# A change to a kernel

A Trainium2 kernel in raw Bass. Each change is traced through the code before it is run; then its result is given, and at the end why.

## The inputs

From the reference program:

~~~python
D_MODEL = 1024
BATCH = 1
SEQ = 512
DEPTH = 1
CHUNK = 64
LEFT_CHUNKS = 8
BAND = LEFT_CHUNKS + 1
EPS = 1e-5
D_FF = 2816
SSD_HEADS = 16
SSD_HEAD_DIM = 64
SSD_INNER = SSD_HEADS * SSD_HEAD_DIM
SSD_GROUPS = 2
SSD_STATE = 128
CONV_WIDTH = 4
CONV_DIM = SSD_INNER + 2 * SSD_GROUPS * SSD_STATE
ATT_HEADS = 8
ATT_HEAD_DIM = 64
ATT_INNER = ATT_HEADS * ATT_HEAD_DIM
MAX_REL = 256
MIX_WIDTH = SSD_INNER + ATT_INNER
PROJ_DIM = SSD_INNER + CONV_DIM + SSD_HEADS + 3 * ATT_INNER
DEPTH_2 = 2
PLE_DIM = 256
N_A_LAYERS = DEPTH_2 // 2
N_B_LAYERS = DEPTH_2 - N_A_LAYERS
GDN_HEADS = 8
GDN_HEAD_DIM = 128
GDN_WIDTH = GDN_HEADS * GDN_HEAD_DIM
GDN_CHUNK = 64
SB_HEADS = 8
SB_HEAD_DIM = 128
SB_WIDTH = SB_HEADS * SB_HEAD_DIM
SB_BLOCK = 128
FFN_HIDDEN = -(-8 * D_MODEL // (3 * 256)) * 256
EPS_2 = 1e-6
_drawn_inputs = setup_inputs
def setup_inputs(seed=0):
    out = dict(first_inputs(seed))
    for name, value in second_inputs(seed + 1).items():
        if name != "x":
            out[name + "_2"] = value
    return out
def setup_inputs(seed=0):
    import zlib
    import numpy as np
    out = dict(_drawn_inputs(seed))
    spreads = {}
    factors = {'ffn1_norm': 3.893,
     'ssd_norm': 3.308,
     'rel_bias': 8.0,
     'ffn2_norm': 6.852,
     'ln_mix_2': 3.123,
     'ln_ffn_2': 3.433,
     'ln_ple_2': 8.0,
     'gdn_norm_2': 5.903,
     'kv_norm_2': 5.655,
     'k_norm_2': 8.0,
     'sb_q_norm_2': 8.0}
    for name, (base, spread) in spreads.items():
        noise = np.random.default_rng([zlib.crc32(name.encode()), seed]).standard_normal(out[name].shape)
        drawn = base * np.exp(spread * noise) if base else spread * noise
        out[name] = __import__('jax').numpy.asarray(drawn.astype(out[name].dtype))
    for name, factor in factors.items():
        out[name] = (out[name] * factor).astype(out[name].dtype)
    return out
~~~

## The kernel

This version passes the check below. Parts that the changes do not touch are left out, as marked.

~~~python
from contextlib import ExitStack, contextmanager
import numpy as np
import concourse.bass as bass
from concourse import mybir
F32, F32R = mybir.dt.float32, mybir.dt.float32r
ALU, ACT, AX = mybir.AluOpType, mybir.ActivationFunctionType, mybir.AxisListType
P = 128
T = 512
NB = T // P
# ... lines 10 to 17 stand in the diff
ATT_HEADS, ATT_DIM = 8, 64
REL = 256
GDN_HEADS = 8
EPS_1, EPS_2 = 1e-5, 1e-6
UNIT = 8 * P
W_SLOTS, RAW_SLOTS = 4, 2
AHEAD = 3
# ... lines 25 to 27 left out
    plan, at = {}, 0
# ... lines 29 to 41 left out
    tiles = [s == r, s >= 0, r >= s, r > s, -(s >= r).astype(np.float32), -np.ones((P, P))]
# ... lines 43 to 45 left out
class Walk:
    def __init__(self):
        self.unit = 0
        self.bank = 0
        self.group = 0
        self.prev_bank = 0
        self.squares = 0
        self.tiles = 0
        self.sums = 0
        self.norms = 0
        self.mids = 0
        self.gated = 0
        self.hups = 0
        self.plo = 0
        self.batches = 0
        self.squared = 0
        self.ffn = 0
    def column_layer(self, count):
        at = (self.unit, self.bank, self.group)
        self.prev_bank = self.bank
        self.unit += count
# ... lines 67 to 72 stand in the diff
        self.unit += units
        self.bank += 4
        self.group ^= 1
        self.squares += 1
        return at
def each(eng, count, body, first=0, begin=0):
    at, end = begin + first, begin + count
    for u in range(begin, at):
        body(0, u)
    laps = (end - at) // 4
# ... lines 83 to 87 left out
    for u in range(at, end):
# ... lines 89 to 95 left out
FFN_UNITS = sum(2 * n + 2 * (n // 2) for n in HALVES)
AT_MIXER1 = FFN_UNITS
AT_MIXER2 = 2 * FFN_UNITS + 33 + 12
GATE_UNIT, OUT_UNIT = 25, 33
FILLS = ((("gate", 0), ("gate", 1), ("gate", 2)), (("gate", 3), ("gate", 4), ("gate", 5)),
# ... lines 101 to 115 stand in the diff
def unit_order(count):
    def place_of(item):
        return GATE_UNIT + item[1] if item[0] == "gate" else OUT_UNIT + 4 * item[1] + item[2]
    mixer2 = [24] + list(range(24)) + [place_of(item) for pair in FILLS + (TAIL2,) for item in pair]
    assert sorted(mixer2) == list(range(41))
    mixer1 = list(range(9)) + list(range(29, 33)) + list(range(17, 21)) + list(range(9, 17)) + list(range(21, 29))
    mixer1 += [33, 34, 39, 40] + list(range(35, 39)) + list(range(41, 45))
    assert sorted(mixer1) == list(range(45))
    mixer3 = list(range(8)) + list(range(16, 24)) + list(range(8, 16))
# ... lines 125 to 130 stand in the diff
    return order
class Chain:
    def __init__(self, eng, sem):
        self.eng, self.sem, self.n, self.turn = eng, sem, 0, 0
    def step(self, ins):
# ... lines 136 to 143 left out
    def loop(self, count, per):
# ... lines 145 to 148 left out
        assert self.n - start == per, (self.n - start, per)
        self.turn, self.n = 0, start + count * per
def build(nc, units, x_t, p_t, vectors, constants, rel_table, out_t):
# ... lines 152 to 154 left out
    def place(name, at, shape, dtype=F32):
# ... lines 156 to 158 left out
    with ExitStack() as ctx:
# ... lines 160 to 162 left out
        w_hi = place("w_hi", 8 * KB, [P, W_SLOTS, UNIT], F32R)
        w_lo = place("w_lo", 24 * KB, [P, W_SLOTS, UNIT], F32R)
        h = place("h", 40 * KB, [P, DK, T])
        x_hi = place("x_hi", 56 * KB, [P, DK, T], F32R)
        x_lo = place("x_lo", 72 * KB, [P, DK, T], F32R)
        mid_hi = place("mid_hi", 88 * KB, [P, 12, T], F32R)
        mid_lo = place("mid_lo", 112 * KB, [P, 12, T], F32R)
        rstd = place("rstd", 136 * KB, [P, T])
# ... lines 171 to 177 left out
        M = 152 * KB
        mask = {name: const[:, i, :] for i, name in enumerate(MASKS)}
        ident, ones = mask["ident"], mask["ones"]
        ff_gate = place("ff_gate", M, [P, 2, T])
        ff_up = place("ff_up", M + 4 * KB, [P, 2, T])
        p_f = place("p_f", M + 48 * KB, [P, 2, T])
# ... lines 184 to 255 left out
        ps = ctx.enter_context(nc.psum_tensor("ps", [P, 8, T], F32))
# ... lines 257 to 261 left out
        s_wlo = sem("w_lo_ready")
        s_used = sem("units_used")
        s_bank = sem("square_result_ready")
        s_free = sem("banks_free")
# ... lines 266 to 268 left out
        s_xlo = sem("x_lo_ready")
        s_msum = sem("sum_over_features_ready")
        s_lnv = sem("log_variance_ready")
        s_rstd = sem("rstd_ready")
        s_act1 = sem("gate_activated")
        s_prod = sem("gated_ready")
        s_mhi = sem("mid_hi_ready")
        s_mlo = sem("mid_lo_ready")
# ... lines 277 to 279 left out
        s_p = sem("p_loaded")
        s_phi = sem("p_hi_ready")
        s_plo = sem("p_lo_ready")
# ... lines 283 to 294 left out
        s_prd = sem("strassen_products_ready")
        s_sv = sem("strassen_steps")
        N_UNITS = units.shape[0]
        NREAL = N_UNITS - 4
        def pe_norm_sum(pe, w, bank):
            if w.norms == 0:
                pe.wait_ge(s_const2, 16)
            pe.wait_ge(s_sum, 8 * (w.norms + 1))
            nc.tensor.matmul(ps[:, bank, :], ones, sum_sq[:, :], start=True, stop=True).then_inc(s_msum, 1)
        def pe_column_layer(pe, w, count, after_first=None, x_hi=x_hi, x_lo=x_lo, sum_after=0):
            n0, b0, g = w.column_layer(count)
            def body(i, j):
                u, slot = i * 4 + j, (n0 + j) % W_SLOTS
                pe.wait_ge(s_wlo, n0 + u + 1)
                pe.wait_ge(s_free, b0 + u + 1)
                for k in range(DK):
                    if j == 0:
                        pe.wait_ge(s_xlo, w.tiles - DK + k + 1)
                    hi, lo = w_hi[:, slot, k * P:(k + 1) * P], w_lo[:, slot, k * P:(k + 1) * P]
# ... lines 314 to 321 left out
        def pe_square_half(pe, w, tiles, rhs, ready):
            n0, b0, g, prev, _ = w.square_layer(tiles // 2)
            for kp in range(tiles // 2):
                slot = (n0 + kp) % W_SLOTS
# ... lines 326 to 328 left out
                for k2 in range(2):
# ... lines 330 to 332 left out
                    for m in range(4):
                        at = k2 * T + m * P
                        hi, lo = w_hi[:, slot, at:at + P], w_lo[:, slot, at:at + P]
# ... lines 336 to 342 left out
        def wait_square(eng, layer, units_, m):
            n0, _, _, _, squares = layer
# ... lines 345 to 348 left out
        def act_round(act, i, n):
            act.wait_ge(s_w[n % RAW_SLOTS], i * 32 + 16 * (n // RAW_SLOTS + 1))
            if n >= W_SLOTS:
                act.wait_ge(s_used, i * 4 + (n + 1 - W_SLOTS))
            begin = T if n - 1 in S_GATES else 0
            nc.scalar.activation(w_hi[:, n % W_SLOTS, begin:], raw[:, n % RAW_SLOTS, begin:], ACT.Copy).then_inc(s_whi, 1)
            if begin:
                x = S_OF[n]
                for part in range(2):
                    act.wait_ge(s_tsum, 4 * x + 3 + part)
                    nc.scalar.activation(t_hi[x % 2][:, 2 * part:2 * part + 2, :], t_sum[x % 2][part][:, :, :], ACT.Copy).then_inc(s_thi, 1)
        def act_ahead(act, n0, i, j):
            act_round(act, i, n0 + j + AHEAD)
        def act_prep(act, w, tiles, gain, ready, squares=True, x_hi=x_hi):
            c = COL[gain][0] if gain else None
            for m in tiles:
                ready(m)
                if gain == "final_mix" and m == 0:
                    act.wait_ge(s_begun, 2)
                if gain:
                    nc.scalar.activation(x_hi[:, m, :], h[:, m, :], ACT.Copy, scale=vec[:, c + m:c + m + 1]).then_inc(s_xhi, 1)
                    w.tiles += 1
                if squares:
                    if w.sums >= 2:
                        act.wait_ge(s_sum, w.sums - 1)
                    nc.scalar.activation(sq[:, m % 2, :], h[:, m, :], ACT.Square).then_inc(s_sq, 1)
                    w.sums += 1
                if gain == "final_mix":
                    if m >= 2:
                        act.wait_ge(s_sum2, m - 1)
                    f = COL["final_norm"][0] + m
                    nc.scalar.activation(sq2[:, m % 2, :], h[:, m, :], ACT.Square, scale=vec[:, f:f + 1]).then_inc(s_sq2, 1)
        def dve_prep(dve, w, tiles, gain, squares=True, x_hi=x_hi, x_lo=x_lo):
            for m in tiles:
                if gain:
                    c = COL[gain][0] + m
                    dve.wait_ge(s_xhi, w.tiles + 1)
                    nc.vector.scalar_tensor_tensor(out=x_lo[:, m, :], in0=h[:, m, :], scalar=vec[:, c:c + 1],
                                                   in1=x_hi[:, m, :].bitcast(F32), op0=ALU.mult, op1=ALU.subtract).then_inc(s_xlo, 1)
                    w.tiles += 1
                if squares:
# ... lines 390 to 392 left out
                    else:
                        dve.wait_ge(s_sum, w.sums)
                        nc.vector.tensor_tensor(sum_sq[:, :], sum_sq[:, :], sq[:, m % 2, :], ALU.add).then_inc(s_sum, 1)
                    w.sums += 1
                if gain == "final_mix":
# ... lines 398 to 400 left out
                    else:
                        dve.wait_ge(s_sum2, m)
                        nc.vector.tensor_tensor(sum2[:, :], sum2[:, :], sq2[:, m % 2, :], ALU.add).then_inc(s_sum2, 1)
        def act_rstd(act, w, bank, eps):
            act.wait_ge(s_msum, w.norms + 1)
            nc.scalar.activation(rstd[:, :], ps[:, bank, :], ACT.Ln, bias=eps, scale=1.0 / D).then_inc(s_lnv, 1)
# ... lines 407 to 414 stand in the diff
                    cols = slice((at + k) * P, (at + k + 1) * P)
                    hi, lo = w_hi[:, slot, cols], w_lo[:, slot, cols]
                    m_hi, m_lo = moving(k)
                    nc.tensor.matmul(out, hi, m_hi, start=(start and k == 0), stop=False, skip_group_check=True)
                    nc.tensor.matmul(out, hi, m_lo, start=False, stop=False, skip_group_check=True)
                    last = nc.tensor.matmul(out, lo, m_hi, start=False, stop=(k == 3), skip_group_check=True)
                last.then_inc(done, 1)
            def sum_product(out, i, moving, start):
                for k in range(4):
                    cols = slice(k * P, (k + 1) * P)
                    hi, lo = t_hi[r][:, i, cols], t_lo[r][i // 2][:, i % 2, cols]
                    m_hi, m_lo = moving(k)
                    nc.tensor.matmul(out, hi, m_hi, start=(start and k == 0), stop=False, skip_group_check=True)
                    nc.tensor.matmul(out, hi, m_lo, start=False, stop=False, skip_group_check=True)
                    last = nc.tensor.matmul(out, lo, m_hi, start=False, stop=(k == 3), skip_group_check=True)
                last.then_inc(s_prd, 1)
            def plain(k0, begin):
                return lambda k: (x_hi[:, k0 + k, begin:begin + HT], x_lo[:, k0 + k, begin:begin + HT])
# ... lines 433 to 446 stand in the diff
            sum_product(b, 2, summed(2), False)
            product(a, gate, 4, plain(4, 0), False, s_used)
            pe.wait_ge(s_sv, 7 * x + 3)
            sum_product(b, 3, plain(4, HT), False)
# ... lines 451 to 489 stand in the diff
            for k in range(4):
                nc.scalar.activation(x_part[:, 2 * k, :], h[:, k, 0:HT], ACT.Copy, scale=vec[:, c + k:c + k + 1]).then_inc(s_xpart, 1)
                nc.scalar.activation(x_part[:, 2 * k + 1, :], h[:, 4 + k, HT:T], ACT.Copy, scale=vec[:, c + 4 + k:c + 5 + k]).then_inc(s_xpart, 1)
        def act_x_sum(act, w, i):
                act.wait_ge(s_xsum, 15 * w.ffn + 9 + 2 * i + 2)
# ... lines 495 to 546 stand in the diff
            gate, up = raw[:, n % RAW_SLOTS, :], raw[:, (n + 1) % RAW_SLOTS, :]
            t1, t2 = t_sum[r][0][:, 0, :], t_sum[r][0][:, 1, :]
            t3, t4 = t_sum[r][1][:, 0, :], t_sum[r][1][:, 1, :]
            for unit in (n, n + 1):
                dve.wait_ge(s_w[unit % RAW_SLOTS], 16 * (unit // RAW_SLOTS + 1))
            if x >= 2:
                dve.wait_ge(s_used, S_GATES[x - 2] + 2)
            nc.vector.tensor_tensor(t1, up[:, 0:T], gate[:, 0:T], ALU.subtract).then_inc(s_tsum, 1)
            nc.vector.tensor_tensor(t3, up[:, 0:T], up[:, T:2 * T], ALU.subtract).then_inc(s_tsum, 1)
            dve.wait_ge(s_tsum, 4 * x + 1)
            nc.vector.tensor_tensor(t2, up[:, T:2 * T], t1, ALU.subtract).then_inc(s_tsum, 1)
            dve.wait_ge(s_tsum, 4 * x + 3)
            nc.vector.tensor_tensor(t4, gate[:, T:2 * T], t2, ALU.subtract).then_inc(s_tsum, 1)
        def dve_x_sums(dve, w, own, part):
            c, f = COL[own][0], w.ffn
            if part == 0:
                for k in range(4):
                    dve.wait_ge(s_xpart, 10 * f + 2 * k + 2)
                    gain = vec[:, c + k:c + k + 1]
                    nc.vector.scalar_tensor_tensor(out=sx_sum[:, k, 0, :], in0=h[:, k, HT:T], scalar=gain, in1=x_part[:, 2 * k + 1, :],
                                                   op0=ALU.mult, op1=ALU.add).then_inc(s_xsum, 1)
                    nc.vector.scalar_tensor_tensor(out=sx_sum[:, k, 2, :], in0=h[:, k, HT:T], scalar=gain, in1=x_part[:, 2 * k, :],
                                                   op0=ALU.mult, op1=ALU.subtract).then_inc(s_xsum, 1)
            else:
                dve.wait_ge(s_xsum, 15 * f + 8)
                nc.vector.tensor_tensor(sx_sum[:, :, 1, :], sx_sum[:, :, 0, :], x_part[:, 0:8:2, :], ALU.subtract).then_inc(s_xsum, 1)
                dve.wait_ge(s_xsum, 15 * f + 9)
                for k in range(4):
                    nc.vector.scalar_tensor_tensor(out=sx_sum[:, k, 3, :], in0=h[:, 4 + k, 0:HT], scalar=vec[:, c + 4 + k:c + 5 + k],
                                                   in1=sx_sum[:, k, 1, :], op0=ALU.mult, op1=ALU.subtract).then_inc(s_xsum, 1)
        def dve_x_sums_lo(dve, w, i):
            dve.wait_ge(s_xpart, 10 * w.ffn + 8 + i + 1)
            nc.vector.tensor_tensor(sx_lo[:, 2 * i:2 * i + 2, :, :].rearrange("p a b t -> p (a b t)"),
# ... lines 580 to 672 stand in the diff
            for m in range(4):
                wait_square(dve, layer, units_, m)
                t = 4 * side + m
                nc.vector.scalar_tensor_tensor(out=h[:, t, :], in0=ps[:, 4 * layer[2] + m, :], scalar=scale, in1=h[:, t, :],
                                               op0=ALU.mult, op1=ALU.add).then_inc(s_free, 1)
                if prep and m:
                    dve_prep(dve, w, [t - 1], gain)
            if prep:
                dve_prep(dve, w, [4 * side + 3], gain)
# ... lines 682 to 731 left out
        PAIR = {p_: n_ for n_, p_ in enumerate(pairs())}
# ... lines 733 to 735 left out
        def score_bank(ib):
            bank, at = ((1, 3 * P), (2, 0), (1, 0), (0, 0))[ib]
# ... lines 738 to 740 left out
        def pe_mixer1(pe, w):
            w.tiles += DK
            n0, b0, g = w.column_layer(9)
# ... lines 744 to 746 left out
            def column_unit(unit, bank):
                slot = unit % W_SLOTS
                pe.wait_ge(s_wlo, unit + 1)
                for k in range(DK):
                    if unit == n0:
                        pe.wait_ge(s_xlo, w.tiles - DK + k + 1)
                    hi, lo = w_hi[:, slot, k * P:(k + 1) * P], w_lo[:, slot, k * P:(k + 1) * P]
# ... lines 754 to 777 left out
            def values(p):
# ... lines 779 to 783 left out
                for a in range(NB):
                    first = PAIR[a, a]
# ... lines 786 to 1298 left out
        N_QKV = 25
# ... lines 1300 to 1354 left out
        LEVEL, MOVED, SETUP, SPARE = (1, 2), (3, 0), (4, 5), (6, 7)
# ... lines 1356 to 1359 left out
        SUM_BANK = (4, 5, 6, 7)
# ... lines 1361 to 1852 left out
                nc.vector.tensor_tensor(wide(gw["at"][j]), ps[:, SETUP[j], :], wide(gw["dm"][j]), ALU.mult).then_inc(s_gin, 1)
# ... lines 1854 to 2429 left out
        def dve_mixer3(dve, w, ch, gain):
            n0, b0, g = w.column_layer(16)
# ... lines 2432 to 2462 left out
            layer = w.square_layer(4)
# ... lines 2464 to 2524 left out
            for side in range(2):
                layer = w.square_layer(2)
# ... lines 2527 to 2538 left out
        def _(sp):
# ... lines 2540 to 2550 left out
            sp.wait_ge(s_wlo, 1)
            load(0, 2)
            sp.dma_start(const[:, :, :], constants[:, :, :]).then_inc(s_const2, 16)
            order = unit_order(N_UNITS)
            for n in range(3, N_UNITS):
                sp.wait_ge(s_wlo, n - 1)
                if n - 2 in S_OF:
                    sp.wait_ge(s_tsum, 4 * S_OF[n - 2] + 4)
# ... lines 2559 to 2565 left out
        def _(pool):
            w = Walk()
            pool_at = [0]
            def split_to(end):
                for n in range(pool_at[0], end):
                    begin = T if n - 1 in S_GATES else 0
                    pool.wait_ge(s_whi, n + 1)
                    nc.gpsimd.tensor_tensor(w_lo[:, n % W_SLOTS, begin:], raw[:, n % RAW_SLOTS, begin:], w_hi[:, n % W_SLOTS, begin:].bitcast(F32),
                                            ALU.subtract).then_inc(s_wlo, 1)
                    if begin:
                        x = S_OF[n]
                        for part in range(2):
                            pool.wait_ge(s_tsum, 4 * x + 4)
                            pool.wait_ge(s_thi, 2 * x + part + 1)
                            nc.gpsimd.tensor_tensor(t_lo[x % 2][part][:, :, :], t_sum[x % 2][part][:, :, :],
# ... lines 2581 to 2590 stand in the diff
            pool_mixer2(pool, w, split_to)
            ffn_walk()
            split_to(NREAL + AHEAD)
        @block.tensor
        def _(pe):
            w = Walk()
            pe.wait_ge(s_begun, 1)
            for _ in range(4):
                nc.tensor.matmul(ps[:, 7, :], p_f[:, 0, 0:P], p_f[:, 0, :], start=True, stop=True)
# ... lines 2600 to 2608 left out
            assert w.unit == NREAL, (w.unit, NREAL)
        @block.scalar
        def _(act):
# ... lines 2612 to 2614 left out
            act_prep(act, w, range(4), "ffn1_norm", lambda m: act.wait_ge(s_x[m // 2], 16), squares=False)
            act_round(act, 0, 1)
            act_prep(act, w, range(4, 8), "ffn1_norm", lambda m: act.wait_ge(s_x[m // 2], 16), squares=False)
# ... lines 2618 to 2629 left out
        def _(dve):
# ... lines 2631 to 2665 left out
        parts, at = [], 0
        for tiles in HALVES:
# ... lines 2668 to 2694 left out
        at, n = COL[name]
# ... lines 2696 to 2723 left out
~~~

## The check

Each version is built for the chip and then run in the instruction-level simulator with its race detector on. The run must end, and the outputs must be finite and agree with the reference within bounds. A version can fail by a data race, a semaphore race, a deadlock, NaN or inf, wrong values, a read of memory that it has not written, or a refusal by the build. The simulator fills memory that was never written with NaN and refuses most reads of bytes that still belong to an earlier tile.

## Change 1, to the kernel above

~~~diff
--- before.py
+++ after.py
@@ -10,8 +10,11 @@
 D = 1024
 DK = D // P
 D_FF = 2816
-HALVES = (6, 6, 6, 4)
-STRASSEN = (((4,), (0, 2, 4), (0, 2, 4), (0, 2)),) + (((3, 5), (0, 2, 4), (0, 2, 4), (0, 2)),) * 3
+HALVES = (2,) * 9 + (4,)
+TILES = sum(HALVES)
+MIDS = 6
+FIRST = (5, 3, 3, 3)
+STRASSEN = tuple(range(f, TILES - 1) for f in FIRST)
 HT = T // 2
 CONV = 4
 SSD_HEADS, SSD_DIM = 16, 64
@@ -67,6 +70,13 @@
         self.bank += count
         self.group ^= 1
         return at
+    def ffn_layers(self):
+        at = (self.unit, self.bank, self.group, self.squares)
+        for tiles in HALVES:
+            self.column_layer(2 * tiles)
+            self.square_layer(tiles // 2)
+            self.square_layer(tiles // 2)
+        return at
     def square_layer(self, units):
         at = (self.unit, self.bank, self.group, self.prev_bank, self.squares)
         self.prev_bank = self.bank
@@ -101,15 +111,45 @@
          (("out", 0, 0), ("out", 1, 0), ("gate", 6)), (("gate", 7), ("out", 0, 1), ("out", 1, 1)))
 AT_MIXER3 = AT_MIXER2 + 41 + FFN_UNITS + 10
 FFN_AT = (0, AT_MIXER1 + 45, AT_MIXER2 + 41, AT_MIXER3 + 32)
-def strassen_units():
-    gates = []
-    for start, layers in zip(FFN_AT, STRASSEN):
-        n = start
-        for tiles, picked in zip(HALVES, layers):
-            gates += [n + 2 * t for t in picked]
-            n += 3 * tiles
-    return gates
-S_GATES = strassen_units()
+def ffn_steps():
+    last = len(HALVES) - 1
+    steps, unit, free = [], 0, 0
+    def tile(t):
+        nonlocal unit, free
+        steps.append(("tile", t, 0, unit, free))
+        unit, free = unit + 2, free + 2
+    def down(c, side):
+        nonlocal unit, free
+        steps.append(("down", c, side, unit, free))
+        unit, free = unit + HALVES[c] // 2, free + 4
+    tile(0)
+    tile(1)
+    for c in range(last):
+        for side in range(2):
+            tile(2 * c + 2 + side)
+            down(c, side)
+    for t in range(2 * last + 2, TILES):
+        tile(t)
+    down(last, 0)
+    down(last, 1)
+    assert unit == FFN_UNITS
+    return steps
+FFN_STEPS = ffn_steps()
+TILE_UNIT = {t: unit for kind, t, _, unit, _ in FFN_STEPS if kind == "tile"}
+TILE_FREE = {t: free for kind, t, _, _, free in FFN_STEPS if kind == "tile"}
+def ffn_order():
+    starts = [sum(HALVES[:c]) for c in range(len(HALVES))]
+    order = []
+    for kind, x, side, _, _ in FFN_STEPS:
+        if kind == "tile":
+            c = max(c for c, start in enumerate(starts) if start <= x)
+            order += [3 * starts[c] + 2 * (x - starts[c]) + n for n in range(2)]
+        else:
+            order += [3 * starts[x] + 2 * HALVES[x] + side * (HALVES[x] // 2) + kp for kp in range(HALVES[x] // 2)]
+    assert sorted(order) == list(range(FFN_UNITS))
+    return order
+S_GATES = [start + TILE_UNIT[t] for start, picked in zip(FFN_AT, STRASSEN) for t in picked]
+FIRST_OF = [sum(len(picked) for picked in STRASSEN[:f]) for f in range(4)]
 S_OF = {n + side: x for x, n in enumerate(S_GATES) for side in range(2)}
 SB_FILLS = ((("v", 0), ("v", 1)), (("v", 2), ("v", 3)), (("out", 0, 0), ("out", 1, 0)), (("out", 0, 1), ("out", 1, 1)))
 TAIL2 = (("out", 0, 2), ("out", 1, 2), ("out", 0, 3), ("out", 1, 3))
@@ -125,6 +165,8 @@
     mixer3 += [24 + 4 * side + kp for kp in range(4) for side in range(2)]
     assert sorted(mixer3) == list(range(32))
     order = list(range(count))
+    for start in FFN_AT:
+        order[start:start + FFN_UNITS] = [start + n for n in ffn_order()]
     order[AT_MIXER3:AT_MIXER3 + 32] = [AT_MIXER3 + n for n in mixer3]
     order[AT_MIXER1:AT_MIXER1 + 45] = [AT_MIXER1 + n for n in mixer1]
     order[AT_MIXER2:AT_MIXER2 + 41] = [AT_MIXER2 + n for n in mixer2]
@@ -407,8 +449,10 @@
             act.wait_ge(s_lnv, w.norms + 1)
             nc.scalar.activation(rstd[:, :], rstd[:, :], ACT.Exp, scale=-0.5).then_inc(s_rstd, 1)
             w.norms += 1
-        def pe_strassen(pe, w, x, n, need, lent, g, pair, first):
-            a, b, c = ps[:, 4 * g + 2 * pair, 0:HT], ps[:, 4 * g + 2 * pair + 1, 0:HT], ps[:, 4 * (g ^ 1) + 2 + pair, 0:HT]
+        def up_bank(g, t):
+            return 4 * g + 2 * (1 - t % 2) + 1
+        def pe_strassen(pe, w, x, n, gate_free, second_free, up_free, g, pair, lent_bank, first):
+            a, b, c = ps[:, 4 * g + 2 * pair, 0:HT], ps[:, 4 * g + 2 * pair + 1, 0:HT], ps[:, lent_bank, 0:HT]
             gate, up, r = n % W_SLOTS, (n + 1) % W_SLOTS, x % 2
             def product(out, slot, at, moving, start, done):
                 for k in range(4):
@@ -433,14 +477,14 @@
             def summed(i):
                 return lambda k: (sx_hi[k // 2][:, k % 2, i, :], sx_lo[:, k, i, :])
             pe.wait_ge(s_wlo, n + 1)
-            pe.wait_ge(s_free, need)
+            pe.wait_ge(s_free, gate_free)
             product(a, gate, 0, plain(0, 0), True, s_prd)
             pe.wait_ge(s_tlo, 2 * x + 1)
-            pe.wait_ge(s_free, need + 1)
+            pe.wait_ge(s_free, second_free)
             if first:
                 pe.wait_ge(s_xsum, 15 * w.ffn + 15)
             sum_product(b, 1, summed(1), True)
-            pe.wait_ge(s_free, lent)
+            pe.wait_ge(s_free, up_free)
             sum_product(c, 0, summed(0), True)
             pe.wait_ge(s_tlo, 2 * x + 2)
             pe.wait_ge(s_sv, 7 * x + 2)
@@ -451,39 +495,71 @@
             pe.wait_ge(s_wlo, n + 2)
             pe.wait_ge(s_sv, 7 * x + 4)
             product(c, up, 4, summed(3), False, s_used)
+        def pe_ffn_tile(pe, w, n0, b0, g, t, picked, sum_after):
+            n, pair = n0 + TILE_UNIT[t], t % 2
+            gate_free = b0 + 4 + TILE_FREE[t - 2] + 1 if t >= 2 else b0 + 2 * t + 1
+            if t - 1 in picked:
+                second_free = b0 + 4 + TILE_FREE[t - 1] + 2
+            else:
+                second_free = b0 + 4 + TILE_FREE[t - 2] + 2 if t >= 2 else b0 + 2 * t + 2
+            if t in picked:
+                up_free = b0 + 4 + TILE_FREE[t - 1] + (1 if t - 1 in picked else 2)
+                pe_strassen(pe, w, S_OF[n], n, gate_free, second_free, up_free, g, pair, up_bank(g, t), S_OF[n] == FIRST_OF[w.ffn])
+                return
+            for u in range(2):
+                slot = (n + u) % W_SLOTS
+                pe.wait_ge(s_wlo, n + u + 1)
+                pe.wait_ge(s_free, second_free if u else gate_free)
+                for k in range(DK):
+                    if t == 0 and u == 0:
+                        pe.wait_ge(s_xlo, w.tiles - DK + k + 1)
+                    hi, lo = w_hi[:, slot, k * P:(k + 1) * P], w_lo[:, slot, k * P:(k + 1) * P]
+                    out = ps[:, 4 * g + 2 * pair + u, :]
+                    nc.tensor.matmul(out, hi, x_hi[:, k, :], start=(k == 0), stop=False)
+                    nc.tensor.matmul(out, hi, x_lo[:, k, :], start=False, stop=False)
+                    last = nc.tensor.matmul(out, lo, x_hi[:, k, :], start=False, stop=(k == DK - 1))
+                last.then_inc(s_used, 1)
+                if 2 * t + u == sum_after:
+                    pe_norm_sum(pe, w, 4 * (g ^ 1))
+                    w.norms += 1
+        def pe_ffn_down(pe, w, n, b0, group, c, free, by_row):
+            tiles, first = HALVES[c], sum(HALVES[:c])
+            items = [(k, m) for k in range(tiles) for m in range(4)]
+            if by_row:
+                items = [(k, m) for m in range(4) for k in range(tiles)]
+            pe.wait_ge(s_free, b0 + 4 + free)
+            for k, m in items:
+                if k % 2 == 0 and m == 0:
+                    pe.wait_ge(s_wlo, n + k // 2 + 1)
+                if m == 0:
+                    pe.wait_ge(s_mlo, w.mids + first + k + 1)
+                slot, at, mid = (n + k // 2) % W_SLOTS, k % 2 * T + m * P, (first + k) % MIDS
+                hi, lo = w_hi[:, slot, at:at + P], w_lo[:, slot, at:at + P]
+                out = ps[:, 4 * group + m, :]
+                nc.tensor.matmul(out, hi, mid_hi[:, mid, :], start=(k == 0), stop=False)
+                nc.tensor.matmul(out, hi, mid_lo[:, mid, :], start=False, stop=False)
+                last = nc.tensor.matmul(out, lo, mid_hi[:, mid, :], start=False, stop=(k == tiles - 1))
+                if k == tiles - 1 and m < 3:
+                    last.then_inc(s_bank, 1)
+                if k % 2 == 1 and m == 3:
+                    last.then_inc(s_used, 1)
         def pe_ffn(pe, w, sum_after=0):
-            for half, tiles in enumerate(HALVES):
-                if half == 0:
-                    w.tiles += DK
-                n0, b0, g = w.column_layer(2 * tiles)
-                picked = STRASSEN[w.ffn][half]
-                for t in range(tiles):
-                    if t in picked:
-                        pe_strassen(pe, w, S_OF[n0 + 2 * t], n0 + 2 * t, b0 + 2 * t + 1, b0 + max(2 * t + 2, 4), g, t % 2,
-                                    half == 0 and t == picked[0])
-                        continue
-                    for u in (2 * t, 2 * t + 1):
-                        slot = (n0 + u) % W_SLOTS
-                        pe.wait_ge(s_wlo, n0 + u + 1)
-                        pe.wait_ge(s_free, b0 + u + 1)
-                        for k in range(DK):
-                            if half == 0 and u == 0:
-                                pe.wait_ge(s_xlo, w.tiles - DK + k + 1)
-                            hi, lo = w_hi[:, slot, k * P:(k + 1) * P], w_lo[:, slot, k * P:(k + 1) * P]
-                            out = ps[:, 4 * g + u % 4, :]
-                            nc.tensor.matmul(out, hi, x_hi[:, k, :], start=(k == 0), stop=False)
-                            nc.tensor.matmul(out, hi, x_lo[:, k, :], start=False, stop=False)
-                            last = nc.tensor.matmul(out, lo, x_hi[:, k, :], start=False, stop=(k == DK - 1))
-                        last.then_inc(s_used, 1)
-                        if half == 0 and u == sum_after:
-                            pe_norm_sum(pe, w, 4 * (g ^ 1))
-                            w.norms += 1
-                mids = w.mids
-                pe.wait_ge(s_free, b0 + 2 * picked[-1] + 6)
-                for side in range(2):
-                    pe_square_half(pe, w, tiles, lambda k: (mid_hi[:, k, :], mid_lo[:, k, :]),
-                                   lambda k: pe.wait_ge(s_mlo, mids + k + 1))
-                w.mids += tiles
+            w.tiles += DK
+            picked = STRASSEN[w.ffn]
+            n0, b0, g, _ = w.ffn_layers()
+            downs = [free for kind, _, _, _, free in FFN_STEPS if kind == "down"]
+            for kind, x, side, unit, free in FFN_STEPS:
+                if kind == "tile":
+                    pe_ffn_tile(pe, w, n0, b0, g, x, picked, sum_after)
+                    continue
+                at = downs.index(free)
+                if x < len(HALVES) - 1:
+                    pe_ffn_down(pe, w, n0 + unit, b0, g ^ 1, x, downs[at - 1] + 4 if at else 0, True)
+                elif side == 0:
+                    pe_ffn_down(pe, w, n0 + unit, b0, g, x, free, False)
+                else:
+                    pe_ffn_down(pe, w, n0 + unit, b0, g ^ 1, x, downs[at - 2] + 4, True)
+            w.mids += TILES
             w.ffn += 1
         def act_x_parts(act, w, own):
             c = COL[own][0]
@@ -495,52 +571,56 @@
                 nc.scalar.activation(sx_hi[i][:, :, :, :].rearrange("p a b t -> p (a b t)"),
                                      sx_sum[:, 2 * i:2 * i + 2, :, :].rearrange("p a b t -> p (a b t)"), ACT.Copy).then_inc(s_xpart, 1)
         def act_ffn(act, w, eps, own, gain, load_p=None, late=False):
-            if not late:
+            picked = STRASSEN[w.ffn]
+            n0, b0, g, _ = w.ffn_layers()
+            rounded = [n0 + AHEAD]
+            def round_to(end):
+                for n in range(rounded[0], n0 + end):
+                    act_round(act, 0, n)
+                rounded[0] = max(rounded[0], n0 + end)
+            if late:
+                round_to(AHEAD + 2)
+                act_rstd(act, w, 4 * (g ^ 1), eps)
+                round_to(AHEAD + 3)
+            else:
+                round_to(AHEAD + 1)
                 act_x_parts(act, w, own)
-            for half, tiles in enumerate(HALVES):
-                n0, b0, g = w.column_layer(2 * tiles)
-                picked = STRASSEN[w.ffn][half]
-                ahead = 0
-                if half == 0:
-                    ahead = 2
-                    if late:
-                        act_ahead(act, n0, 0, 0)
-                        act_ahead(act, n0, 0, 1)
-                        act_rstd(act, w, 4 * (g ^ 1), eps)
+                act_rstd(act, w, 4 * (g ^ 1), eps)
+                round_to(AHEAD + 3)
+                act_x_sum(act, w, 0)
+                act_x_sum(act, w, 1)
+            if load_p is not None:
+                act.dma_start(p_f[:, :, :], p_t[load_p].rearrange("(k p) t -> p k t", p=P)).then_inc(s_p, 16)
+            for kind, x, side, unit, free in FFN_STEPS:
+                if kind == "tile":
+                    pair = x % 2
+                    round_to(unit + 2 + AHEAD)
+                    act.wait_ge(s_free, b0 + 4 + free + 1)
+                    nc.scalar.activation(ff_gate[:, pair, :], ff_gate[:, pair, :], ACT.Silu).then_inc(s_act1, 1)
+                    act.wait_ge(s_prod, w.gated + x + 1)
+                    product = ps[:, up_bank(g, x), :] if x in picked else ff_up[:, pair, :]
+                    nc.scalar.activation(mid_hi[:, x % MIDS, :], product, ACT.Copy).then_inc(s_mhi, 1)
+                    if late and x == 0:
                         act_x_parts(act, w, own)
-                    else:
-                        act_rstd(act, w, 4 * (g ^ 1), eps)
-                        act_ahead(act, n0, 0, 0)
-                        act_ahead(act, n0, 0, 1)
-                    if load_p is not None:
-                        act.dma_start(p_f[:, :, :], p_t[load_p].rearrange("(k p) t -> p k t", p=P)).then_inc(s_p, 16)
-                mids, gated = w.mids, w.gated
-                for t in range(tiles):
-                    pair = t % 2
-                    if 2 * t >= ahead:
-                        act_ahead(act, n0, 0, 2 * t)
-                    act.wait_ge(s_free, b0 + 2 * t + 5)
-                    nc.scalar.activation(ff_gate[:, pair, :], ff_gate[:, pair, :], ACT.Silu).then_inc(s_act1, 1)
-                    if 2 * t + 1 >= ahead:
-                        act_ahead(act, n0, 0, 2 * t + 1)
-                    act.wait_ge(s_prod, gated + t + 1)
-                    product = ps[:, 4 * (g ^ 1) + 2 + pair, :] if t in picked else ff_up[:, pair, :]
-                    nc.scalar.activation(mid_hi[:, t, :], product, ACT.Copy).then_inc(s_mhi, 1)
-                    if half == 0 and picked[0] - 3 <= t < picked[0] - 1:
-                        act_x_sum(act, w, t - picked[0] + 3)
-                if half == 3 and load_p is not None:
-                    act.wait_ge(s_p, 16 * (w.plo // 2 + 1))
-                    for k in range(2):
-                        nc.scalar.activation(mid_hi[:, 4 + k, :], p_f[:, k, :], ACT.Copy).then_inc(s_phi, 1)
-                w.mids += tiles
-                w.gated += tiles
-                for side in range(2):
-                    layer = w.square_layer(tiles // 2)
-                    for kp in range(tiles // 2):
-                        act_ahead(act, layer[0], 0, kp)
-                    if half == 3:
-                        act_prep(act, w, range(4 * side, 4 * side + 4), gain,
-                                 lambda m: act.wait_ge(s_free, layer[1] + m % 4 + 5))
+                    if late and x == 3:
+                        act_x_sum(act, w, 0)
+                        act_x_sum(act, w, 1)
+                    if x == TILES - 1 and load_p is not None:
+                        act.wait_ge(s_p, 16 * (w.plo // 2 + 1))
+                        for k in range(2):
+                            nc.scalar.activation(mid_hi[:, 4 + k, :], p_f[:, k, :], ACT.Copy).then_inc(s_phi, 1)
+                elif x < len(HALVES) - 1:
+                    round_to(unit + 1 + AHEAD)
+                elif side == 0:
+                    round_to(unit + 2 + AHEAD)
+                    act_prep(act, w, range(4), gain, lambda m: act.wait_ge(s_free, b0 + 4 + free + m + 1))
+                else:
+                    round_to(unit + 1 + AHEAD)
+                    act_prep(act, w, range(4, 7), gain, lambda m: act.wait_ge(s_free, b0 + 4 + free + m - 3))
+                    round_to(unit + 2 + AHEAD)
+                    act_prep(act, w, [7], gain, lambda m: act.wait_ge(s_free, b0 + 4 + free + m - 3))
+            w.mids += TILES
+            w.gated += TILES
             w.ffn += 1
         def dve_weight_sums(dve, x):
             n, r = S_GATES[x], x % 2
@@ -580,93 +660,96 @@
                                     sx_sum[:, 2 * i:2 * i + 2, :, :].rearrange("p a b t -> p (a b t)"),
                                     sx_hi[i][:, :, :, :].rearrange("p a b t -> p (a b t)").bitcast(F32), ALU.subtract).then_inc(s_xsum, 1)
         def dve_ffn(dve, w, scale, own, gain, split_p=False, late=False):
+            picked = STRASSEN[w.ffn]
+            n0, b0, g, squares = w.ffn_layers()
+            mids, gated = w.mids, w.gated
             if not late:
                 dve_x_sums(dve, w, own, 0)
                 dve_x_sums(dve, w, own, 1)
-            for half, tiles in enumerate(HALVES):
-                n0, b0, g = w.column_layer(2 * tiles)
-                picked = STRASSEN[w.ffn][half]
-                if half == 0:
-                    dve.wait_ge(s_rstd, w.norms + 1)
-                    w.norms += 1
-                mids, gated = w.mids, w.gated
-                def plain(t):
-                    pair, u = t % 2, 2 * t
-                    dve.wait_ge(s_used, n0 + u + 1)
-                    nc.vector.tensor_tensor(ff_gate[:, pair, :], ps[:, 4 * g + u % 4, :], rstd[:, :], ALU.mult).then_inc(s_free, 1)
-                    if half == 0 and t == picked[0] - 2:
-                        dve_weight_sums(dve, S_OF[n0 + 2 * picked[0]])
-                    dve.wait_ge(s_used, n0 + u + 2)
-                    nc.vector.tensor_tensor(ff_up[:, pair, :], ps[:, 4 * g + u % 4 + 1, :], rstd[:, :], ALU.mult).then_inc(s_free, 1)
-                    dve.wait_ge(s_act1, gated + t + 1)
-                    dve.wait_ge(s_free, b0 + u + 6)
-                    nc.vector.tensor_tensor(ff_up[:, pair, :], ff_up[:, pair, :], ff_gate[:, pair, :], ALU.mult).then_inc(s_prod, 1)
-                def plain_lo(t):
-                    dve.wait_ge(s_mhi, mids + t + 1)
-                    nc.vector.tensor_tensor(mid_lo[:, t, :], ff_up[:, t % 2, :], mid_hi[:, t, :].bitcast(F32), ALU.subtract).then_inc(s_mlo, 1)
-                def strassen_first(t):
-                    x = S_OF[n0 + 2 * t]
-                    pair = t % 2
-                    a, b = ps[:, 4 * g + 2 * pair, 0:HT], ps[:, 4 * g + 2 * pair + 1, 0:HT]
-                    p1, u2 = ff_gate[:, pair, 0:HT], ff_up[:, pair, 0:HT]
-                    dve.wait_ge(s_prd, 5 * x + 1)
-                    nc.vector.tensor_copy(p1, a).then_inc(s_sv, 1)
-                    dve.wait_ge(s_prd, 5 * x + 2)
-                    dve.wait_ge(s_sv, 7 * x + 1)
-                    nc.vector.tensor_tensor(u2, b, p1, ALU.add).then_inc(s_sv, 1)
-                def strassen_rest(t):
-                    n = n0 + 2 * t
-                    x = S_OF[n]
-                    pair = t % 2
-                    gate, up = ps[:, 4 * g + 2 * pair, :], ps[:, 4 * (g ^ 1) + 2 + pair, :]
-                    b, c, d, e = ps[:, 4 * g + 2 * pair + 1, 0:HT], up[:, 0:HT], up[:, HT:T], gate[:, HT:T]
-                    p1, u2, u3 = ff_gate[:, pair, 0:HT], ff_up[:, pair, 0:HT], ff_up[:, pair, HT:T]
-                    dve.wait_ge(s_prd, 5 * x + 4)
-                    nc.vector.tensor_tensor(u3, b, p1, ALU.add).then_inc(s_sv, 1)
-                    dve.wait_ge(s_sv, 7 * x + 3)
-                    nc.vector.tensor_tensor(d, c, u3, ALU.add).then_inc(s_sv, 1)
-                    if t + 2 in picked:
-                        dve_weight_sums(dve, x + 1)
-                    dve.wait_ge(s_prd, 5 * x + 5)
-                    nc.vector.tensor_tensor(e, b, p1, ALU.add).then_inc(s_sv, 1)
-                    dve.wait_ge(s_sv, 7 * x + 5)
-                    nc.vector.tensor_tensor(ff_gate[:, pair, :], gate, rstd[:, :], ALU.mult).then_inc(s_free, 1)
-                    dve.wait_ge(s_used, n + 2)
-                    nc.vector.tensor_tensor(c, c, u2, ALU.add).then_inc(s_sv, 1)
-                    dve.wait_ge(s_sv, 7 * x + 6)
-                    nc.vector.tensor_tensor(up, up, rstd[:, :], ALU.mult).then_inc(s_sv, 1)
-                    dve.wait_ge(s_act1, gated + t + 1)
-                    dve.wait_ge(s_sv, 7 * x + 7)
-                    nc.vector.tensor_tensor(up, up, ff_gate[:, pair, :], ALU.mult).then_inc(s_prod, 1)
-                    dve.wait_ge(s_mhi, mids + t + 1)
-                    nc.vector.tensor_tensor(mid_lo[:, t, :], up, mid_hi[:, t, :].bitcast(F32), ALU.subtract).then_inc(s_mlo, 1)
-                    dve.wait_ge(s_mlo, mids + t + 1)
-                    dve.sem_inc(s_free, 1)
-                for t in range(tiles):
-                    if t in picked:
-                        strassen_first(t)
-                        if t and t - 1 not in picked:
-                            plain_lo(t - 1)
-                        strassen_rest(t)
+            dve.wait_ge(s_rstd, w.norms + 1)
+            w.norms += 1
+            def plain(t):
+                pair, n = t % 2, n0 + TILE_UNIT[t]
+                dve.wait_ge(s_used, n + 1)
+                nc.vector.tensor_tensor(ff_gate[:, pair, :], ps[:, 4 * g + 2 * pair, :], rstd[:, :], ALU.mult).then_inc(s_free, 1)
+                if t + 1 in picked:
+                    dve_weight_sums(dve, S_OF[n0 + TILE_UNIT[t + 1]])
+                dve.wait_ge(s_used, n + 2)
+                nc.vector.tensor_tensor(ff_up[:, pair, :], ps[:, 4 * g + 2 * pair + 1, :], rstd[:, :], ALU.mult).then_inc(s_free, 1)
+                if not late and t == 0:
+                    dve_x_sums_lo(dve, w, 0)
+                    dve_x_sums_lo(dve, w, 1)
+                dve.wait_ge(s_act1, gated + t + 1)
+                dve.wait_ge(s_free, b0 + 4 + TILE_FREE[t] + 2)
+                nc.vector.tensor_tensor(ff_up[:, pair, :], ff_up[:, pair, :], ff_gate[:, pair, :], ALU.mult).then_inc(s_prod, 1)
+                dve.wait_ge(s_mhi, mids + t + 1)
+                nc.vector.tensor_tensor(mid_lo[:, t % MIDS, :], ff_up[:, pair, :], mid_hi[:, t % MIDS, :].bitcast(F32), ALU.subtract).then_inc(s_mlo, 1)
+            def strassen(t):
+                pair, n = t % 2, n0 + TILE_UNIT[t]
+                x = S_OF[n]
+                gate, up = ps[:, 4 * g + 2 * pair, :], ps[:, up_bank(g, t), :]
+                a, b = gate[:, 0:HT], ps[:, 4 * g + 2 * pair + 1, 0:HT]
+                c, d, e = up[:, 0:HT], up[:, HT:T], gate[:, HT:T]
+                p1, u2, u3 = ff_gate[:, pair, 0:HT], ff_up[:, pair, 0:HT], ff_up[:, pair, HT:T]
+                dve.wait_ge(s_prd, 5 * x + 1)
+                nc.vector.tensor_copy(p1, a).then_inc(s_sv, 1)
+                dve.wait_ge(s_prd, 5 * x + 2)
+                dve.wait_ge(s_sv, 7 * x + 1)
+                nc.vector.tensor_tensor(u2, b, p1, ALU.add).then_inc(s_sv, 1)
+                dve.wait_ge(s_prd, 5 * x + 4)
+                nc.vector.tensor_tensor(u3, b, p1, ALU.add).then_inc(s_sv, 1)
+                dve.wait_ge(s_sv, 7 * x + 3)
+                nc.vector.tensor_tensor(d, c, u3, ALU.add).then_inc(s_sv, 1)
+                if t + 1 in picked:
+                    dve_weight_sums(dve, x + 1)
+                dve.wait_ge(s_prd, 5 * x + 5)
+                nc.vector.tensor_tensor(e, b, p1, ALU.add).then_inc(s_sv, 1)
+                dve.wait_ge(s_sv, 7 * x + 5)
+                nc.vector.tensor_tensor(ff_gate[:, pair, :], gate, rstd[:, :], ALU.mult).then_inc(s_free, 1)
+                dve.wait_ge(s_used, n + 2)
+                nc.vector.tensor_tensor(c, c, u2, ALU.add).then_inc(s_sv, 1)
+                dve.wait_ge(s_sv, 7 * x + 6)
+                nc.vector.tensor_tensor(up, up, rstd[:, :], ALU.mult).then_inc(s_sv, 1)
+                dve.wait_ge(s_act1, gated + t + 1)
+                dve.wait_ge(s_sv, 7 * x + 7)
+                nc.vector.tensor_tensor(up, up, ff_gate[:, pair, :], ALU.mult).then_inc(s_prod, 1)
+                dve.wait_ge(s_mhi, mids + t + 1)
+                nc.vector.tensor_tensor(mid_lo[:, t % MIDS, :], up, mid_hi[:, t % MIDS, :].bitcast(F32), ALU.subtract).then_inc(s_mlo, 1)
+                dve.wait_ge(s_mlo, mids + t + 1)
+                dve.sem_inc(s_free, 1)
+            for kind, x, side, unit, free in FFN_STEPS:
+                if kind == "tile":
+                    if x in picked:
+                        strassen(x)
                     else:
-                        plain(t)
-                        if t + 1 not in picked:
-                            plain_lo(t)
-                        if half == 0 and late and t < 2:
-                            dve_x_sums(dve, w, own, t)
-                        if half == 0 and t == picked[0] - 2:
-                            dve_x_sums_lo(dve, w, 0)
-                            dve_x_sums_lo(dve, w, 1)
-                if half == 3 and split_p:
-                    dve.wait_ge(s_phi, w.plo + 2)
-                    for k in range(2):
-                        nc.vector.tensor_tensor(mid_lo[:, 4 + k, :], p_f[:, k, :], mid_hi[:, 4 + k, :].bitcast(F32), ALU.subtract).then_inc(s_plo, 1)
-                w.mids += tiles
-                w.gated += tiles
-                for side in range(2):
-                    dve_add_to_h(dve, w, tiles // 2, side, scale, gain, half == 3)
-                    if side == 0 and half < 3:
-                        dve_weight_sums(dve, S_OF[n0 + 3 * tiles])
+                        plain(x)
+                    if late and 1 <= x < 3:
+                        dve_x_sums(dve, w, own, x - 1)
+                    if late and x == 3:
+                        dve_x_sums_lo(dve, w, 0)
+                        dve_x_sums_lo(dve, w, 1)
+                    if x == TILES - 1 and split_p:
+                        dve.wait_ge(s_phi, w.plo + 2)
+                        for k in range(2):
+                            nc.vector.tensor_tensor(mid_lo[:, 4 + k, :], p_f[:, k, :], mid_hi[:, 4 + k, :].bitcast(F32), ALU.subtract).then_inc(s_plo, 1)
+                    continue
+                end = x == len(HALVES) - 1
+                group = g if end and side == 0 else g ^ 1
+                for m in range(4):
+                    if m < 3:
+                        dve.wait_ge(s_bank, 3 * squares + m + 1)
+                    else:
+                        dve.wait_ge(s_used, n0 + unit + HALVES[x] // 2)
+                    t = 4 * side + m
+                    nc.vector.scalar_tensor_tensor(out=h[:, t, :], in0=ps[:, 4 * group + m, :], scalar=scale, in1=h[:, t, :],
+                                                   op0=ALU.mult, op1=ALU.add).then_inc(s_free, 1)
+                    if end and m:
+                        dve_prep(dve, w, [t - 1], gain)
+                if end:
+                    dve_prep(dve, w, [4 * side + 3], gain)
+                squares += 1
+            w.mids += TILES
+            w.gated += TILES
             w.ffn += 1
         def dve_add_to_h(dve, w, units_, side, scale, gain, prep=True):
             layer = w.square_layer(units_)
@@ -2581,10 +2664,7 @@
                                                     t_hi[x % 2][:, 2 * part:2 * part + 2, :].bitcast(F32), ALU.subtract).then_inc(s_tlo, 1)
                 pool_at[0] = end
             def ffn_walk():
-                for tiles in HALVES:
-                    w.column_layer(2 * tiles)
-                    w.square_layer(tiles // 2)
-                    w.square_layer(tiles // 2)
+                w.ffn_layers()
             ffn_walk()
             pool_mixer1(pool, w, split_to)
             ffn_walk()
~~~

### Trace

1. Diff in order.
   - Constants: `HALVES` becomes nine 2s and a 4, `MIDS = 6`, and `STRASSEN` becomes tile ranges 5..20 and 3..20 three times.
   - `Walk.ffn_layers` advances unit, bank, group and squares.
   - `ffn_steps` and `ffn_order` interleave tiles with downs, and `unit_order` uses that order.
   - `pe_strassen` takes three free counts and a lent bank in group g.
   - `pe_ffn`, `act_ffn` and `dve_ffn` are rewritten around `FFN_STEPS` (s_free, s_used, s_bank, s_mlo, s_tsum, mid slots t % 6).
   - Pool's walk calls `ffn_layers`.

2. Totals. The tiles sum to 22. `FFN_UNITS` is 9·6+12 = 66, as before. Steps give 44 + 9·2 + 4 = 66. Frees are 44 + 20·4 = 124, and the Walk's bank total is 9·12 + 16 = 124. Toggles are 30 against 12, both even, so the next group is unchanged. Squares rise by 20, matching 20 downs with three `s_bank` increments each.

3. Weight order. Stream positions run 0,1 (t0), 2,3 (t1), 4,5 (t2), 6 (down), 7,8 (t3), 9, 10,11 (t4), and so on. Source units for t0 and t1 are 0..3, so the first three loads are unaffected. The source base 3·starts[c] matches 3 units per tile. Tile 21 lies in chunk 9 (start 18): 54 + 6 = 60. The host packing is left out beyond `for tiles in HALVES:`; the source formula follows the same column-then-two-sides layout.

4. PSUM banks of group g. Tile t uses 4g+2·(t%2) and the bank after it; Strassen also uses the other pair's second bank. Question: can tile 6's c overwrite tile 5's b? `up_free` is `TILE_FREE[t - 1] + 1`. That increment sits on the gate multiply, issued after `dve.wait_ge(s_sv, 7 * x + 5)`, so e, the last reader of b, is complete. Tile 7's b falls in tile 6's lent bank and waits `TILE_FREE[t - 1] + 2`, the `sem_inc` after mid_lo completes; ACT's read precedes mid_lo through `s_mhi`.
   - First trip, t=5: tile 4 is plain, `up_free` is its second free, and b waits tile 3's second free.
   - Last, t=21 (plain): its up unit waits tile 20's second free.

5. Group g^1. Down(0,0) waits b0+4, that is, all earlier frees. The norm sum also uses bank 4(g^1); down(0,0) waits `s_mlo` for tiles 0 and 1, which follow rstd and therefore ACT's Ln read. Later downs wait the previous down's four frees. Down(9,0) uses g after every tile is freed. Down(9,1) uses g^1 after `downs[at - 2] + 4`, which is down(8,1). Frees come from DVE in order, so the thresholds name the right increments.

6. Mid ring. Tile 6 rewrites slot 0, read by down(0,0) and down(0,1). ACT writes it after tile 6's gate free, and DVE had earlier waited `s_bank` and `s_used` of down(0,1). Those increments are on the matmuls themselves, and the Trainium skill says the engine-attached increment fires on completion and matmuls complete in program order. At the end, tiles 18..21 hold slots 0..3. Slots 4 and 5 held 16 and 17, whose downs DVE finished before tile 20, so writing p there after tile 21 is ordered.

7. Does weight prefetch deadlock? Take Strassen tile t at unit n, next tile at n+3.
   - DVE's sums need raw n+3 and n+4. Load n+4 needs the split of n+2, whose round ACT made in the preceding down step (`round_to(unit + 1 + AHEAD)`, unit n-1, through n+2).
   - ACT's tile step rounds through n+4. Round n+3 needs s_used ≥ n. Round n+4 needs n+1, posted by `product(a, gate, 4, ...)`, then s_tsum of the next x.
   - DVE issues those sums after `s_prd` 5x+4 and s_sv 7x+4, needing nothing further from ACT. PE reaches these before needing tile t's Silu.
   The chain closes without a cycle.

8. First pick. For FIRST=3, tile 2 has units 4 and 5; sums need raw 7 and 8. Load 8 needs split 6, rounded in ACT's tile 1 step (`round_to` 7). For FIRST=5, tile 4 has unit 10 and needs raw 13 and 14; unit 12 is rounded at down(0,1), unit 9. At the end, tile 20 has unit 58; ACT rounds through 62, needing 59 used, the gate.

9. Buffers of sums. `t_hi` for x+1 overwrites x-1's; round n+4 waits s_used ≥ n+1, past tile t-1. `t_sum` reuse keeps its own wait on `S_GATES[x - 2] + 2`. The raw slot is held by sp's `s_tsum` wait, since `S_OF` is in stream positions.

10. Interleaving moves h updates early: are the x sums still taken from the old h? In the late path ACT's parts follow tile 0. DVE part 0 after tile 1 waits all eight parts, and part 1 reads h after tile 2, before DVE's down(0,0). In the other path both happen before tile 0. The order holds.

11. Counts of s_xsum: 8+1+4 = 13, then 2 lo = 15. Late: ACT sums after tile 3 need 11 and 13, already issued after tile 2; lo follows tile 3; tile 5 then finds 15. Which call passes `late` is left out. The late schedule fits FIRST=5; with FIRST=3 tile 3 would wait for lo that DVE issues after it. Squares deferred at startup (`squares=False` for ffn1_norm) are consistent with the first layer being the late one, whose FIRST is 5.

12. Non-late start. ACT rounds n0+3 (needs prior units only), does the parts and rstd, then rounds n0+4 and n0+5 (needs n0+2 used). DVE waits rstd before tile 0's multiply; PE's tile 0 needs no DVE free of this layer. Lo sums inside plain(0) wait ACT's x sums, which precede ACT's Silu. No cycle.

13. Final downs. Rounds reach 67, then 68, then 69, the required n0+66+AHEAD. Round n0+68 needs 65 used, which by-row posts at m=3, k=1. ACT does preps 4..6 before it, so DVE's preps 4 and 5 proceed. DVE's m=3 waits 66 used, independent of that. By-row `s_bank` increments are in m order, and each accumulation group has its own bank with its own start.

14. DVE operands: each instruction has at most one PSUM input (`c`, `up`, `gate` or `b` against SBUF). ff_gate and ff_up pairs are reused after `s_act1` and `s_mhi`. Buffer placement for x_part and sx_sum is left out.

15. Weighing: no fault was found in the printed lines. The riskiest access is the lent bank inside group g, closed by `up_free = b0 + 4 + TILE_FREE[t - 1] + (1 if t - 1 in picked else 2)` and the matching `second_free`. Remaining doubt lies in hidden placements and the hidden `late` argument. The forecast is a pass.

Verdict before the run: it passes the check (chance of passing: 84 in 100).

### Result

The version passed the check. It also gave the right result on a Trainium2 chip.

## Why change 1 passed

A near version failed with a data race:

~~~text
PsumBankConflict: PSUM bank conflict (core 0): PE WRITE(ps) and the earlier DVE READ(ps) both use PSUM bank 4, partitions 0-31, and nothing orders them: the earlier instruction is DVE instruction #1494 and engine PE is only synchronized with DVE instructions through #1492.
Prior Instruction I-25443 : DVE TensorTensor wait:S[square_result_ready]>=132 out=[dt.float32@h_52_set+1024:[[4096, 128], [1, 512]]] in=[dt.float32@ps_set+2048:[[4096, 128], [1, 512]], dt.float32@h_52_set+1024:[[4096, 128], [1, 512]]] op=AluOpType.add  update:S[banks_free]++1
[cut]
~~~

From that version to this one:

~~~diff
--- before.py
+++ after.py
@@ -498,9 +498,9 @@
         def pe_ffn_tile(pe, w, n0, b0, g, t, picked, sum_after):
             n, pair = n0 + TILE_UNIT[t], t % 2
-            gate_free = b0 + 4 + (TILE_FREE[t - 2] + 1 if t >= 2 else 0)
+            gate_free = b0 + 4 + TILE_FREE[t - 2] + 1 if t >= 2 else b0 + 2 * t + 1
             if t - 1 in picked:
                 second_free = b0 + 4 + TILE_FREE[t - 1] + 2
             else:
-                second_free = b0 + 4 + (TILE_FREE[t - 2] + 2 if t >= 2 else 0)
+                second_free = b0 + 4 + TILE_FREE[t - 2] + 2 if t >= 2 else b0 + 2 * t + 2
             if t in picked:
                 up_free = b0 + 4 + TILE_FREE[t - 1] + (1 if t - 1 in picked else 2)
@@ -510,6 +510,5 @@
                 slot = (n + u) % W_SLOTS
                 pe.wait_ge(s_wlo, n + u + 1)
-                if t >= 2 or u == 1:
-                    pe.wait_ge(s_free, second_free if u else gate_free)
+                pe.wait_ge(s_free, second_free if u else gate_free)
                 for k in range(DK):
                     if t == 0 and u == 0:
~~~

The easiest place to break is entry to a layer: tiles 0 and 1 write banks whose last readers belong to the preceding layer.

Here `gate_free` for them is `b0 + 2 * t + 1` and `second_free` is `b0 + 2 * t + 2`, and every unit of a plain tile runs `pe.wait_ge(s_free, second_free if u else gate_free)`. Frees up to b0+4 precede this layer's own, so these waits reach back to the older reads.

The near version guarded that wait with `if t >= 2 or u == 1:`, so both first gate units skipped it. Tile 1's still came behind tile 0's up unit, which waited b0+4, so only tile 0's gate ran with no `s_free` wait on the older reads. Its message shows DVE #1494 reading `ps_set+2048`, which is bank 4, with its increment on `banks_free`, while PE was synchronized only through #1492. The message does not name the PE write, but tile 0's gate is the only unit whose wait the repair makes stronger, and it writes bank 4 when g = 1; a norm sum behind it already waits on DVE through `s_sum`. The reader's own code is left out.

The rule is the message's: two engines on one bank and quadrant with nothing ordering them. The Trainium skill's PSUM page agrees that such a collision is an error on the chip. The near version on a chip: not run.

Inside the layer, `up_free` uses `TILE_FREE[t - 1] + 1` after a Strassen tile and `+ 2` after a plain one, keeping the lent bank ordered.

The trace in hindsight. The forecast was right.

The lent-bank check in step 4 closes a real risk, but it starts at t=5, and no step tests the entry waits of tiles 0 and 1. Step 5 covers only g^1 at entry, and step 12 says only that tile 0 "needs no DVE free of this layer". That is true, since b0+1 is below b0+5, but it leaves the previous layer's reads unexamined. The near version broke there.

Step 11 rested on a guess about which call passes `late`; step 14 left buffer placement open, and step 3 the host packing. The pass settles all three for the checked run. The same version also gave the right result on the chip.

To carry over. When a layer's bank waits are rewritten, check the first writes into each PSUM bank against the preceding layer's last reads, as well as the reuse inside the layer.
